# A change to a kernel

A Trainium2 kernel in raw Bass. Each change is traced through the code before it is run; then its result is given, and at the end why.

## The inputs

From the reference program:

~~~python
D_MODEL = 2048
BATCH = 1
SEQ = 256
DEPTH = 1
MIX_WIDTH = D_MODEL
POOL_WINDOWS = (2, 4, 8, 16)
N_POOL_GROUPS = len(POOL_WINDOWS)
POOL_WIDTH = MIX_WIDTH // 2
POOL_GROUP_DIM = POOL_WIDTH // N_POOL_GROUPS
FOURIER_WIDTH = MIX_WIDTH - POOL_WIDTH
N_FOURIER_HEADS = 4
FOURIER_HEAD_DIM = FOURIER_WIDTH // N_FOURIER_HEADS
N_EXPERT_GROUPS = 4
EXPERTS_PER_GROUP = 4
N_EXPERTS = N_EXPERT_GROUPS * EXPERTS_PER_GROUP
TOP_K_IN_GROUP = 2
EXPERT_FF = D_MODEL // 4
RMS_EPS = 1e-6
kernel_name = "hybrid_pool_fourier_hmoe_block"
_drawn_inputs = setup_inputs
def setup_inputs(seed: int = 0) -> dict:
    key = jax.random.key(seed)
    ks = jax.random.split(key, 20)
    f32 = jnp.float32
    nrm = lambda k, shp, fan: jax.random.normal(k, shp, f32) * (fan ** -0.5)
    return {
        "x": jax.random.normal(ks[0], (BATCH, SEQ, D_MODEL), f32),
        "g_mix": 1.0 + 0.02 * jax.random.normal(ks[1], (D_MODEL,), f32),
        "w_in": nrm(ks[2], (D_MODEL, MIX_WIDTH), D_MODEL),
        "w_pool": nrm(ks[3], (N_POOL_GROUPS, POOL_GROUP_DIM, POOL_GROUP_DIM), POOL_GROUP_DIM),
        "pool_scale": 1.0 + 0.02 * jax.random.normal(ks[4], (POOL_WIDTH,), f32),
        "w_fourier": nrm(ks[5], (N_FOURIER_HEADS, FOURIER_HEAD_DIM, FOURIER_HEAD_DIM), FOURIER_HEAD_DIM),
        "w_out": nrm(ks[6], (MIX_WIDTH, D_MODEL), MIX_WIDTH),
        "g_ffn": 1.0 + 0.02 * jax.random.normal(ks[7], (D_MODEL,), f32),
        "w_group_router": nrm(ks[8], (D_MODEL, N_EXPERT_GROUPS), D_MODEL),
        "b_group_router": 0.01 * jax.random.normal(ks[9], (N_EXPERT_GROUPS,), f32),
        "w_expert_router": nrm(ks[10], (D_MODEL, N_EXPERTS), D_MODEL),
        "b_expert_router": 0.01 * jax.random.normal(ks[11], (N_EXPERTS,), f32),
        "w_gate": nrm(ks[12], (N_EXPERTS, D_MODEL, EXPERT_FF), D_MODEL),
        "w_up": nrm(ks[13], (N_EXPERTS, D_MODEL, EXPERT_FF), D_MODEL),
        "w_down": nrm(ks[14], (N_EXPERTS, EXPERT_FF, D_MODEL), EXPERT_FF),
        "g_final": 1.0 + 0.02 * jax.random.normal(ks[15], (D_MODEL,), f32),
    }
def setup_inputs(seed=0):
    import zlib
    import numpy as np
    out = dict(_drawn_inputs(seed))
    spreads = {}
    factors = {'g_mix': 3.026,
     'pool_scale': 3.107,
     'g_ffn': 4.738,
     'b_group_router': 8.0,
     'b_expert_router': 15.216,
     'g_final': 7.556}
    for name, (base, spread) in spreads.items():
        noise = np.random.default_rng([zlib.crc32(name.encode()), seed]).standard_normal(out[name].shape)
        drawn = base * np.exp(spread * noise) if base else spread * noise
        out[name] = __import__('jax').numpy.asarray(drawn.astype(out[name].dtype))
    for name, factor in factors.items():
        out[name] = (out[name] * factor).astype(out[name].dtype)
    return out
~~~

## The kernel

This version passes the check below. Parts that the changes do not touch are left out, as marked.

~~~python
import concourse.bass as bass
from concourse import mybir
from concourse.alu_op_type import AluOpType as ALU
from contextlib import ExitStack
import numpy as np
P = 128
SEQ, D = 256, 2048
TC = SEQ // P
NB, BLK = 4, 512
KPB = BLK // P
KK = D // P
POOL_GROUPS, HEADS, HD = 4, 4, 256
HC = HD // P
WINDOWS = (2, 4, 8, 16)
GROUPS, PER_GROUP = 4, 4
EXPERTS = GROUPS * PER_GROUP
LOGITS = GROUPS + EXPERTS
FF = 512
FC = FF // P
CAP = 64
PAIRS = EXPERTS // 2
EPS = 1e-6
SLOTS = 16
MIX_SLOTS = 8
LATE_SLOTS = 4
SLOT = KPB * BLK
PAIR_SLABS = 2 * 3 * KPB
TURN_PAIRS = 2
TURNS = PAIRS // TURN_PAIRS
LAPS = TURN_PAIRS * PAIR_SLABS // SLOTS
HALF = SLOT // 2
FAR = 1.0e30
C_ID, C_TRI, C_ONES, C_IOTA, C_IDX = 0, P, 2 * P, 3 * P, 3 * P + CAP
C_FULL = C_IDX + EXPERTS
MAX_ROUNDS = SEQ // CAP
C_WIDTH = C_FULL + MAX_ROUNDS - 1
def build(nc, x, g_mix, w_in, w_pool, pool_scale, w_fourier, w_out, g_ffn, w_group_router,
          b_group_router, w_expert_router, b_expert_router, w_gate, w_up, w_down, g_final,
          consts, dft_tokens, dft_channels, pool_windows, out):
    f32, f32r, i32 = mybir.dt.float32, mybir.dt.float32r, mybir.dt.int32
    ACT = mybir.ActivationFunctionType
    AX = mybir.AxisListType
    ctx = ExitStack()
    with ctx:
        def sem(name):
            return ctx.enter_context(nc.semaphore(name))
        def sb(name, shape, dt=f32, where=ctx):
            return where.enter_context(nc.sbuf_tensor(name, shape, dt))
        slot = [sb(f"slot{i}", [P, SLOT]) for i in range(SLOTS - LATE_SLOTS)]
        xs = sb("xs", [P, TC, D])
        u = sb("u", [P, TC, D])
        cst = sb("cst", [P, C_WIDTH])
        group_w = sb("group_w", [P, NB, KPB * GROUPS])
        expert_w = sb("expert_w", [P, NB, KPB * EXPERTS])
        router_w = sb("router_w", [P, KK, LOGITS])
        gmix = sb("gmix", [P, KK])
        gffn = sb("gffn", [P, KK])
        pscale = sb("pscale", [P, POOL_GROUPS * HC])
        bias = sb("bias", [P, LOGITS])
        ssq = sb("ssq", [P, TC, NB])
        rms = sb("rms", [P, TC])
        rinv = sb("rinv", [P, TC])
        rinv2 = sb("rinv2", [P, TC])
        sel = sb("sel", [P, TC, EXPERTS])
        comb = sb("comb", [P, TC, EXPERTS])
        rank = sb("rank", [P, TC, EXPERTS])
        rounds = sb("rounds", [P, 1], i32)
        junk = sb("junk", [P, BLK])
        logit = sb("logit", [P, TC, LOGITS])
        hit = sb("hit", [P, TC, EXPERTS])
        first_group = sb("first_group", [P, TC, GROUPS])
        masked = sb("masked", [P, TC, EXPERTS])
        masked2 = sb("masked2", [P, TC, EXPERTS])
        best = sb("best", [P, TC, EXPERTS])
        second = sb("second", [P, TC, EXPERTS])
        top = sb("top", [P, 4, TC])
# ... lines 77 to 88 left out
        mid = sb("mid", [P, 2, HEADS, HC * SEQ], f32, early)
# ... lines 90 to 99 left out
        gfin = sb("gfin", [P, D])
        bank = [ctx.enter_context(nc.psum_tensor(f"bank{i}", [P, BLK], f32)) for i in range(8)]
        ident, tri = cst[:, C_ID:C_ID + P], cst[:, C_TRI:C_TRI + P]
        bound = cst[:, C_FULL:C_FULL + MAX_ROUNDS - 1]
        ones, iota = cst[:, C_ONES:C_ONES + P], cst[:, C_IOTA:C_IOTA + CAP]
        index = cst[:, C_IDX:C_IDX + EXPERTS]
        x2t = mid[:, 0].rearrange("p h (k c) -> p h k c", k=KPB)
        snap = u[:, :, :].rearrange("p t (k c) -> p t k c", k=KK)
        ab, pooled = mid[:, 0], mid[:, 1]
        pq = u[:, 0, :].rearrange("p (h n) -> p h n", h=HEADS)
        real = u[:, 1, :].rearrange("p (h n) -> p h n", h=HEADS)
        AHEAD = 1
# ... lines 112 to 120 left out
        squares = sem("squares")
        mean_ready = sem("mean_ready")
        root_ready = sem("root_ready")
        rinv_ready = sem("rinv_ready")
# ... lines 125 to 131 left out
        unit_dve = sem("unit_dve")
# ... lines 133 to 135 left out
        x2t_out = sem("x2t_out")
        snapped = sem("snapped")
        x2_squares = sem("x2_squares")
        logits_done = sem("logits_done")
        step = sem("step")
        exp_ready = sem("exp_ready")
        exp_asked = sem("exp_asked")
# ... lines 143 to 155 left out
        scaled = sem("scaled")
        last_squares = sem("last_squares")
        last_mean = sem("last_mean")
        last_root = sem("last_root")
        last_rinv = sem("last_rinv")
        y_pool = sem("y_pool")
        y_act = sem("y_act")
        y_dve = sem("y_dve")
        out_done = sem("out_done")
# ... lines 165 to 169 left out
        HALVES = 2 * NB * NB
        U_AB, U_MEAN, U_PQ, U_WP, U_WF, UNITS = 0, 4, 8, 12, 16, 20
        SWAPS = 14
        GATHER_USE, SCATTER_USE = (0, 1, 2, 5), (3, 4, 6, 7, 8, 9, 10, 11)
        N_COS = SEQ // 2 + 1
        ORDER = [*range(MIX_SLOTS, SLOTS - LATE_SLOTS), *range(MIX_SLOTS), *range(SLOTS - LATE_SLOTS, SLOTS)]
        LOADED = [16 * 2 * NB * NB // MIX_SLOTS] * MIX_SLOTS + [32, 16, 16, 16] + [0] * LATE_SLOTS
        def slot_of(j):
            return ORDER[j % SLOTS]
        def freed(j, turn):
            return AHEAD + turn * LAPS + j // SLOTS + 1
        block = ctx.enter_context(nc.Block())
        @block.sync
        def _(sp):
            for ahead in slot_free:
                sp.sem_inc(ahead, AHEAD)
            def load_x(g):
                sp.dma_start(xs[:, :, g * BLK:(g + 1) * BLK],
                             x.rearrange("(t p) n -> p t n", p=P)[:, :, g * BLK:(g + 1) * BLK]).then_inc(x_in[g], 16)
            def load_slab(w, b, g, before):
                j = b * NB + g
                if before + j >= MIX_SLOTS:
                    sp.wait_ge(lo_ready, 2 * (before + j - MIX_SLOTS) + 2)
                s = j % MIX_SLOTS
                sp.dma_start(slot[s][:].rearrange("p (k n) -> p k n", k=KPB), w[b, g]).then_inc(slot_full[s], 16)
            for b in range(NB):
                for g in range(NB):
                    if b == 0:
                        load_x(g)
                    load_slab(w_in_v, b, g, 0)
            for s, at, view in ((8, 0, dft_tokens.rearrange("(s p) n -> p s n", p=P)),
                                   (8, TC * SEQ, dft_channels.rearrange("(s p) n -> p s n", p=P)),
                                   (9, 0, pool_windows.rearrange("(s p) n -> p s n", p=P)),
                                   (10, 0, w_pool.rearrange("g (s p) n -> p (g s) n", p=P)),
                                   (11, 0, w_fourier.rearrange("g (s p) n -> p (g s) n", p=P))):
                n = view.shape[1] * view.shape[2]
                sp.dma_start(slot[s][:, at:at + n].rearrange("p (k n) -> p k n", k=view.shape[1]),
                             view).then_inc(slot_full[s], 16)
            for b in range(NB):
                for g in range(NB):
                    load_slab(w_out_v, b, g, NB * NB)
            sp.wait_ge(unit_done, UNITS)
            def load_turn(pairs, turn, first=False):
                for j in range(TURN_PAIRS * PAIR_SLABS):
                    i, k = divmod(j, PAIR_SLABS)
                    s = slot_of(j)
                    if k < 4 * NB:
                        e, w = k % 2, (gate_v, up_v)[k % 4 // 2]
                        src = w[bass.ds(pairs + i, 1), e, k // 4]
                    else:
                        src = down_v[bass.ds(pairs + i, 1), k % 2, (k - 4 * NB) // 2]
                    if first and j < SLOTS:
                        if s < MIX_SLOTS:
                            sp.wait_ge(lo_ready, 2 * HALVES - 2 * (MIX_SLOTS - 1 - s))
                        if s >= SLOTS - LATE_SLOTS:
                            sp.wait_ge(half_used, 2 * HALVES)
                    else:
                        sp.wait_ge(slot_free[s], freed(j, turn) - 1)
                    sp.dma_start(slot[s][:], src.rearrange("q p n -> p (q n)")).then_inc(slot_full[s], 16)
            load_turn(0, 0, first=True)
            with sp.Fori(1, TURNS) as q:
                load_turn(q * TURN_PAIRS, q)
            sp.wait_ge(rounds_ready, 1)
            more = sp.value_load(rounds[0:1, 0:1], min_val=1, max_val=MAX_ROUNDS)
            with sp.If(more > 1):
                with sp.Fori(1, more) as r:
                    with sp.Fori(0, TURNS) as q:
                        load_turn(q * TURN_PAIRS, r * TURNS + q)
            for ready, n, t, a, b in ((y_pool, 1, 0, 0, D), (y_act, 1, 1, 0, D // 2), (y_dve, 1, 1, D // 2, D)):
                sp.wait_ge(ready, n)
                sp.dma_start(out[t * P:(t + 1) * P, a:b], u[:, t, a:b]).then_inc(out_done, 16)
            sp.wait_ge(out_done, 48)
        @block.tensor
        def _(pe):
# ... lines 244 to 247 left out
            def turn_x(g):
                pe.wait_ge(x_in[g], 16)
                if g >= 2:
                    pe.wait_ge(h_lo, KPB * (g - 1))
                for k in range(KPB):
                    for t in range(TC):
                        src = xs[:, t, g * BLK:(g + 1) * BLK].rearrange("p (c k) -> p k c", k=KPB)[:, k]
                        dst = bank[4 + (g % 2) * 2 + k // 2][:, (k % 2) * SEQ + t * P:(k % 2) * SEQ + (t + 1) * P]
                        last = nc.tensor.transpose(dst, src, ident)
                last.then_inc(x_turned, 1)
            def half_products(b, g, h, before):
                pe.wait_ge(lo_ready, before + (b * NB + g) * 2 + h + 1)
                for kl in range(2):
                    kk = g * KPB + h * 2 + kl
                    for t in range(TC):
                        dst = bank[2 * (b % 2) + t][:, :]
                        hi_t, lo_t = (m[:, kk, t * P:(t + 1) * P] for m in (tr_hi, tr_lo))
                        hi_w, lo_w = (m[:, h, kl * BLK:(kl + 1) * BLK] for m in (w_hi, w_lo))
                        nc.tensor.matmul(dst, hi_t, hi_w, start=kk == 0, stop=False)
                        nc.tensor.matmul(dst, hi_t, lo_w, start=False, stop=False)
                        last = nc.tensor.matmul(dst, lo_t, hi_w, start=False, stop=kk == KK - 1)
                last.then_inc(half_used, 1)
            turn_x(0)
            for b in range(NB):
                if b >= 2:
                    pe.wait_ge(u_out, b - 1)
                    pe.wait_ge(u_out_act, b - 1)
                for g in range(NB):
                    if b == 0:
                        pe.wait_ge(h_lo, KPB * (g + 1))
                    half_products(b, g, 0, 0)
                    if b == 0 and g + 1 < NB:
                        turn_x(g + 1)
                    half_products(b, g, 1, 0)
            pe.wait_ge(u_out, NB)
            pe.wait_ge(u_out_act, NB)
# ... lines 284 to 329 left out
            def turn_x2(b):
                for t in range(TC):
                    pe.wait_ge(x2_out, TC * b + t + 1)
                    if b:
                        pe.wait_ge(x2t_out, TC * (b - 1) + t + 1)
                    for k in range(KPB):
                        src = xs[:, t, b * BLK:(b + 1) * BLK].rearrange("p (c k) -> p k c", k=KPB)[:, k]
                        last = nc.tensor.transpose(bank[4 + t][:, k * P:(k + 1) * P], src, ident)
                    last.then_inc(x2_turned, 1)
            def logit_products(b):
                for t in range(TC):
                    pe.wait_ge(x2t_out, TC * b + t + 1)
                    for k in range(KPB):
                        last = nc.tensor.matmul(bank[6 + t][:, 0:LOGITS], x2t[:, b % 2 * TC + t, k],
                                                router_w[:, b * KPB + k], start=b == 0 and k == 0,
                                                stop=b == NB - 1 and k == KPB - 1)
                if b == NB - 1:
                    last.then_inc(logits_done, 1)
            pe.wait_ge(unit_dve, 4 * HEADS)
            pe.wait_ge(router_scaled, 1)
            for b in range(NB):
                if b >= 2:
                    pe.wait_ge(x2_out, TC * (b - 1))
                for g in range(NB):
                    for h in range(2):
                        half_products(b, g, h, HALVES)
                    if b and g == 0:
                        turn_x2(b - 1)
                    if b and g == 1:
                        logit_products(b - 1)
            turn_x2(NB - 1)
            logit_products(NB - 1)
            pe.wait_ge(sel_ready, 1)
            for col, parts in ((0, ((tri, 0),)), (1, ((ones, 0), (tri, 1))), (2, ((ones, 0), (ones, 1)))):
                for i, (m, t) in enumerate(parts):
                    last = nc.tensor.matmul(bank[6][:, col * EXPERTS:(col + 1) * EXPERTS], m, sel[:, t],
# ... lines 366 to 371 left out
            def read_out(pair, use):
                pe.wait_ge(swap_free[use % 2], AHEAD + pair * (SWAPS // 2) + use // 2 + 1)
            def bank_free(pair, use):
                pe.wait_ge(swap_free[use % 2], AHEAD + pair * (SWAPS // 2) + use // 2)
            def scatter(pair, j, use):
                t, n = divmod(j, NB)
                bank_free(pair, use)
                nc.tensor.matmul(bank[6 + use % 2][:, :], put_t[:, t * P:(t + 1) * P],
                                 expert_out[:, n * BLK:(n + 1) * BLK], start=True, stop=True).then_inc(swap_full, 1)
            def gather(pair, g):
                use = GATHER_USE[g]
                bank_free(pair, use)
                for k in range(KPB):
                    for t in range(TC):
                        last = nc.tensor.matmul(bank[6 + use % 2][:, k * P:(k + 1) * P], snap[:, t, g * KPB + k],
                                                pick[:, t], start=t == 0, stop=t == TC - 1)
                last.then_inc(swap_full, 1)
            def slab_in(j, turn):
                pe.wait_ge(slot_full[slot_of(j)], turn * (16 * LAPS) + LOADED[slot_of(j)] + 16 * (j // SLOTS + 1))
# ... lines 391 to 455 left out
        def _(act):
# ... lines 457 to 467 left out
            def h_block(g):
                act.wait_ge(x_turned, g + 1)
                for k in range(KPB):
                    kk = g * KPB + k
                    src = bank[4 + (g % 2) * 2 + k // 2][:, (k % 2) * SEQ:(k % 2 + 1) * SEQ]
                    nc.scalar.mul(tr_hi[:, kk], src, gmix[:, kk:kk + 1]).then_inc(h_hi, 1)
            def high_part(b, g, h, before):
                j = b * NB + g
                if h == 0:
                    act.wait_ge(slot_full[j % MIX_SLOTS], 16 * ((before // 2 + j) // MIX_SLOTS + 1))
                if before + 2 * j + h >= 2:
                    act.wait_ge(half_used, before + 2 * j + h - 1)
                nc.scalar.copy(w_hi[:, h], slot[j % MIX_SLOTS][:, h * HALF:(h + 1) * HALF]).then_inc(hi_ready, 1)
            def u_block(b):
                act.wait_ge(rinv_ready, 1)
                act.wait_ge(half_used, 2 * NB * (b + 1))
                nc.scalar.mul(u[:, 0, b * BLK:(b + 1) * BLK], bank[2 * (b % 2)][:, :], rinv[:, 0:1]).then_inc(u_out_act, 1)
            for b in range(NB):
                for g in range(NB):
                    if b == 0:
                        h_block(g)
                    for h in range(2):
                        high_part(b, g, h, 0)
                        if b == 1 and g == 0 and h == 0:
                            for t in range(TC):
                                last = nc.scalar.activation(mid[:, t].rearrange("p h n -> p (h n)"), xs[:, t],
                                                            ACT.Square, accum_out=ssq[:, t, 0:1])
                            last.then_inc(squares, 1)
                            act.wait_ge(mean_ready, 1)
                            nc.scalar.activation(rms[:], rms[:], ACT.Sqrt).then_inc(root_ready, 1)
                    if b and g == 0:
                        u_block(b - 1)
            u_block(NB - 1)
            for h in range(HEADS):
                act.wait_ge(unit_done, U_AB + h + 1)
                nc.scalar.copy(ab[:, h], bank[h][:, :]).then_inc(unit_act, 1)
            for h in range(HEADS):
                act.wait_ge(unit_done, U_PQ + h + 1)
# ... lines 506 to 512 left out
            for h in range(HEADS):
                act.wait_ge(unit_done, U_WF + h + 1)
                m = (POOL_GROUPS + h) * HC
                nc.scalar.copy(tr_hi[:, m:m + HC].rearrange("p c n -> p (c n)"), bank[h][:, :]).then_inc(unit_act, 1)
            def turned_block(b):
                for t in range(TC):
                    act.wait_ge(x2_turned, TC * b + t + 1)
                    nc.scalar.copy(x2t[:, b % 2 * TC + t].rearrange("p k c -> p (k c)"), bank[4 + t][:, :]).then_inc(x2t_out, 1)
            def square_block(b):
                for t in range(TC):
                    act.wait_ge(x2_out, TC * b + t + 1)
                    if b or t:
                        act.wait_ge(x2_squares, TC * b + t)
                    nc.scalar.activation(junk[:], xs[:, t, b * BLK:(b + 1) * BLK], ACT.Square,
                                         accum_out=ssq[:, t, b:b + 1]).then_inc(x2_squares, 1)
# ... lines 528 to 534 left out
                        square_block(b - 1)
            square_block(NB - 1)
            turned_block(NB - 1)
            act.wait_ge(logits_done, 1)
            act.dma_start(gfin[:], g_final.unsqueeze(0).to_broadcast([P, D])).then_inc(gfin_in, 16)
            act.wait_ge(exp_asked, 1)
            nc.scalar.activation(rms[:], rms[:], ACT.Sqrt).then_inc(exp_ready, 1)
            act.wait_ge(exp_asked, 2)
            nc.scalar.activation(exps[:], to_exp[:], ACT.Exp).then_inc(exp_ready, 1)
            act.wait_ge(rounds_ready, 1)
            more = act.value_load(rounds[0:1, 0:1], min_val=1, max_val=MAX_ROUNDS)
# ... lines 546 to 568 left out
            for j in range(TC * NB):
# ... lines 570 to 572 left out
                    act.wait_ge(last_squares, j)
                nc.scalar.activation(junk[:], xs[:, t, n * BLK:(n + 1) * BLK], ACT.Square,
                                     accum_out=ssq[:, t, n:n + 1]).then_inc(last_squares, 1)
                if j in (NB, 2 * NB - 1):
                    t = j // NB if j > NB else 0
                    act.wait_ge(last_mean, t + 1)
                    nc.scalar.activation(rms[:, t:t + 1], rms[:, t:t + 1], ACT.Sqrt).then_inc(last_root, 1)
            act.wait_ge(last_rinv, TC)
            act.wait_ge(scaled, NB + 2)
            nc.scalar.mul(u[:, 1, 0:D // 2], u[:, 1, 0:D // 2], rinv[:, 1:2]).then_inc(y_act, 1)
        @block.gpsimd
        def _(pool):
            pool.wait_ge(logits_done, 1)
            nc.gpsimd.memset(expert_out[:], 0.0).then_inc(zeroed, 1)
            nc.gpsimd.memset(put_t[:], 0.0).then_inc(zeroed, 1)
            pool.wait_ge(rounds_ready, 1)
            more = pool.value_load(rounds[0:1, 0:1], min_val=1, max_val=MAX_ROUNDS)
            pool.wait_ge(gfin_in, 16)
            for j in range(NB + 2):
                t, n = divmod(j, NB)
                pool.wait_ge(swap_free[j % 2], AHEAD + more * PAIRS * (SWAPS // 2) + j // 2 + 1)
                cols = slice(n * BLK, (n + 1) * BLK)
                nc.gpsimd.tensor_tensor(u[:, t, cols], xs[:, t, cols], gfin[:, cols], ALU.mult).then_inc(scaled, 1)
            pool.wait_ge(last_rinv, 1)
            pool.wait_ge(scaled, NB)
            nc.gpsimd.tensor_scalar(u[:, 0], u[:, 0], rinv[:, 0:1], None, ALU.mult).then_inc(y_pool, 1)
        @block.vector
        def _(dve):
            dve.sem_inc(rank_moved, AHEAD)
            steps = [0]
            def link(instruction):
                steps[0] += 1
                instruction.then_inc(step, 1)
                dve.wait_ge(step, steps[0])
            def h_block(g):
                for k in range(KPB):
                    kk = g * KPB + k
                    dve.wait_ge(h_hi, (kk // 2 + 1) * 2)
                    src = bank[4 + (g % 2) * 2 + k // 2][:, (k % 2) * SEQ:(k % 2 + 1) * SEQ]
                    nc.vector.scalar_tensor_tensor(out=tr_lo[:, kk], in0=src, scalar=gmix[:, kk:kk + 1],
                                                   in1=tr_hi[:, kk].bitcast(f32), op0=ALU.mult,
                                                   op1=ALU.subtract).then_inc(h_lo, 1)
            def low_part(b, g, h, before):
                j = b * NB + g
                dve.wait_ge(hi_ready, before + 2 * j + h + 1)
                nc.vector.tensor_tensor(w_lo[:, h], slot[j % MIX_SLOTS][:, h * HALF:(h + 1) * HALF],
                                        w_hi[:, h].bitcast(f32), ALU.subtract).then_inc(lo_ready, 1)
            def u_block(b):
                dve.wait_ge(half_used, 2 * NB * (b + 1))
                nc.vector.tensor_scalar(u[:, 1, b * BLK:(b + 1) * BLK], bank[2 * (b % 2) + 1][:, :],
                                        rinv[:, 1:2], None, ALU.mult).then_inc(u_out, 1)
            dve.wait_ge(first_in, 16 * 2)
            for b in range(NB):
                for g in range(NB):
                    if b == 0:
                        h_block(g)
                    for h in range(2):
                        low_part(b, g, h, 0)
                        if b == 1 and g == 0 and h == 0:
                            dve.wait_ge(squares, 1)
                            nc.vector.tensor_scalar(rms[:], ssq[:, :, 0], 1.0 / D, EPS, ALU.mult, ALU.add).then_inc(mean_ready, 1)
                            dve.wait_ge(root_ready, 1)
                            nc.vector.reciprocal(rinv[:], rms[:]).then_inc(rinv_ready, 1)
                            dve.wait_ge(rinv_ready, 1)
                    if b and g == 0:
                        u_block(b - 1)
            u_block(NB - 1)
            dve.wait_ge(small_in, 16 * 6)
            for w, first, n in ((group_w, 0, GROUPS), (expert_w, GROUPS, EXPERTS)):
                last = nc.vector.tensor_tensor(router_w[:, :, first:first + n],
                                               w[:].rearrange("p g (k n) -> p (g k) n", n=n),
                                               gffn[:].unsqueeze(2).to_broadcast([P, KK, n]), ALU.mult)
# ... lines 645 to 671 left out
            def x2_block(b):
                dve.wait_ge(half_used, HALVES + 2 * NB * (b + 1))
                for t in range(TC):
                    cols = xs[:, t, b * BLK:(b + 1) * BLK]
                    nc.vector.tensor_tensor(cols, bank[2 * (b % 2) + t][:, :], cols, ALU.add).then_inc(x2_out, 1)
            def snap_block(b):
                for t in range(TC):
                    dve.wait_ge(x2_out, TC * b + t + 1)
                    nc.vector.tensor_copy(snap[:, t, b * KPB:(b + 1) * KPB],
                                          xs[:, t, b * BLK:(b + 1) * BLK].rearrange("p (c k) -> p k c", k=KPB)).then_inc(snapped, 1)
# ... lines 682 to 690 left out
            snap_block(NB - 1)
            def wide(row, n):
                return row.unsqueeze(2).to_broadcast([P, TC, n])
            def first_max(values, n, row, mask):
                idx = index[:, EXPERTS - n:].unsqueeze(1).to_broadcast([P, TC, n])
                link(nc.vector.tensor_reduce(top[:, row], values, AX.X, ALU.max))
                link(nc.vector.tensor_tensor(hit[:, :, 0:n], values, wide(top[:, row], n), ALU.is_equal))
                link(nc.vector.tensor_tensor(hit[:, :, 0:n], hit[:, :, 0:n], idx, ALU.mult))
                link(nc.vector.tensor_reduce(top[:, 3], hit[:, :, 0:n], AX.X, ALU.min))
                link(nc.vector.tensor_tensor(mask, idx, wide(top[:, 3], n), ALU.is_equal))
            dve.wait_ge(x2_squares, TC * NB)
            link(nc.vector.tensor_reduce(rms[:], ssq[:], AX.X, ALU.add))
            nc.vector.tensor_scalar(rms[:], rms[:], 1.0 / D, EPS, ALU.mult, ALU.add).then_inc(exp_asked, 1)
            dve.wait_ge(exp_ready, 1)
            link(nc.vector.reciprocal(rinv2[:], rms[:]))
            dve.wait_ge(logits_done, 1)
            for t in range(TC):
                last = nc.vector.scalar_tensor_tensor(out=logit[:, t], in0=bank[6 + t][:, 0:LOGITS], scalar=rinv2[:, t:t + 1],
                                                      in1=bias[:], op0=ALU.mult, op1=ALU.add)
            link(last)
            of_group, of_expert = logit[:, :, 0:GROUPS], logit[:, :, GROUPS:LOGITS]
            first_max(of_group, GROUPS, 0, first_group[:])
            nc.vector.tensor_tensor(to_exp[:, :, 0:GROUPS], of_group, wide(top[:, 0], GROUPS), ALU.subtract)
            link(nc.vector.tensor_scalar(first_group[:], first_group[:], FAR, -FAR, ALU.mult, ALU.add))
            link(nc.vector.tensor_tensor(masked[:].rearrange("p t (g e) -> p t g e", g=GROUPS),
                                         of_expert.rearrange("p t (g e) -> p t g e", g=GROUPS),
                                         first_group[:].unsqueeze(3).to_broadcast([P, TC, GROUPS, PER_GROUP]), ALU.add))
            first_max(masked[:], EXPERTS, 1, best[:])
            link(nc.vector.scalar_tensor_tensor(out=masked2[:], in0=best[:], scalar=-2.0 * FAR, in1=masked[:],
                                                op0=ALU.mult, op1=ALU.add))
            first_max(masked2[:], EXPERTS, 2, second[:])
            nc.vector.tensor_tensor(to_exp[:, :, GROUPS], top[:, 2], top[:, 1], ALU.subtract).then_inc(exp_asked, 1)
            nc.vector.tensor_tensor(sel[:], best[:], second[:], ALU.add).then_inc(sel_ready, 1)
            dve.wait_ge(exp_ready, 2)
# ... lines 725 to 732 left out
            dve.wait_ge(ranks_done, 1)
            link(nc.vector.tensor_reduce(fullest[:], bank[6][:, 2 * EXPERTS:3 * EXPERTS], AX.X, ALU.max))
            link(nc.vector.tensor_scalar(over[:, 0:MAX_ROUNDS - 1], bound, fullest[:, 0:1], None, ALU.is_lt))
            link(nc.vector.tensor_reduce(over[:, MAX_ROUNDS - 1:MAX_ROUNDS], over[:, 0:MAX_ROUNDS - 1], AX.X, ALU.add))
            link(nc.vector.tensor_tensor(rank[:].rearrange("p t e -> p (t e)"), bank[6][:, 0:2 * EXPERTS],
                                         sel[:].rearrange("p t e -> p (t e)"), ALU.mult))
            link(nc.vector.tensor_scalar(rank[:], rank[:], -1.0, None, ALU.add))
            nc.vector.tensor_scalar(rounds[:], over[:, MAX_ROUNDS - 1:MAX_ROUNDS], 1.0, None, ALU.add).then_inc(rounds_ready, 1)
            dve.wait_ge(rounds_ready, 1)
            more = dve.value_load(rounds[0:1, 0:1], min_val=1, max_val=MAX_ROUNDS)
            def add_block(pair, j, use):
                t, n = divmod(j, NB)
                dve.wait_ge(swap_full, pair * SWAPS + use + 1)
                cols = xs[:, t, n * BLK:(n + 1) * BLK]
                nc.vector.tensor_tensor(cols, bank[6 + use % 2][:, :], cols, ALU.add).then_inc(swap_free[use % 2], 1)
            def x2_written(pair):
                for i in range(2):
                    dve.wait_ge(swap_free[i], AHEAD + pair * (SWAPS // 2))
# ... lines 751 to 782 left out
            def norm(t, part):
                if part == 0:
                    dve.wait_ge(last_squares, NB * (t + 1))
                    link(nc.vector.tensor_reduce(rms[:, t:t + 1], ssq[:, t], AX.X, ALU.add))
                    nc.vector.tensor_scalar(rms[:, t:t + 1], rms[:, t:t + 1], 1.0 / D, EPS, ALU.mult, ALU.add).then_inc(last_mean, 1)
                else:
                    dve.wait_ge(last_root, t + 1)
                    nc.vector.reciprocal(rinv[:, t:t + 1], rms[:, t:t + 1]).then_inc(last_rinv, 1)
# ... lines 791 to 802 left out
def tables():
    consts = np.zeros((P, C_WIDTH), np.float32)
    consts[:, C_ID:C_ID + P] = np.eye(P)
    consts[:, C_TRI:C_TRI + P] = np.triu(np.ones((P, P)))
    consts[:, C_ONES:C_ONES + P] = 1.0
    consts[:, C_IOTA:C_IOTA + CAP] = np.arange(CAP)
    consts[:, C_IDX:C_IDX + EXPERTS] = np.arange(EXPERTS) - EXPERTS
    consts[:, C_FULL:] = CAP * np.arange(1, MAX_ROUNDS)
    angle = 2.0 * np.pi / SEQ * (np.outer(np.arange(SEQ), np.arange(SEQ)) % SEQ)
    half = SEQ // 2
    dft_tokens = np.concatenate([np.cos(angle[:, :half + 1]), np.sin(angle[:, 1:half])], 1) / np.sqrt(SEQ)
# ... lines 814 to 825 left out
_INS = ["x", "g_mix", "w_in", "w_pool", "pool_scale", "w_fourier", "w_out", "g_ffn", "w_group_router",
        "b_group_router", "w_expert_router", "b_expert_router", "w_gate", "w_up", "w_down", "g_final"]
def kernel(**inputs):
# ... lines 829 to 835 left out
    for name, a in given.items():
        arrays[f"in_{name}"] = a
        args.append(nc.dram_tensor(f"in_{name}", a.shape, mybir.dt.from_np(a.dtype), kind="ExternalInput").ap())
    args.append(nc.dram_tensor("out_y", (SEQ, D), mybir.dt.float32, kind="ExternalOutput").ap())
# ... lines 840 to 843 left out
~~~

## The check

Each version is built for the chip and then run in the instruction-level simulator with its race detector on. The run must end, and the outputs must be finite and agree with the reference within bounds. A version can fail by a data race, a semaphore race, a deadlock, NaN or inf, wrong values, a read of memory that it has not written, or a refusal by the build. The simulator fills memory that was never written with NaN and refuses most reads of bytes that still belong to an earlier tile. The race detector takes semaphore waits and drains, with what follows from them, as order. Queue order serves between TensorE's matmuls and transposes, except in the row-tile case below; on another engine it does not order a compute instruction's write after an earlier compute instruction's read, whatever the distance. It also counts as data races, when nothing orders them, two engines on one PSUM bank and 32-partition quadrant, reads included; two matmuls from different row tiles of one tiling mode into one bank and quadrant; and two Pool instructions in which different Q7 cores both read or both write the same 16 partitions, the cores being counted from each operand's start partition. A wait on an engine's compute instruction covers its earlier compute instructions. Most reads of SBUF or PSUM bytes last written under another tensor's name are refused, padding included.

## Change 1, to the kernel above

~~~diff
--- before.py
+++ after.py
@@ -33,7 +33,9 @@
 C_ID, C_TRI, C_ONES, C_IOTA, C_IDX = 0, P, 2 * P, 3 * P, 3 * P + CAP
 C_FULL = C_IDX + EXPERTS
 MAX_ROUNDS = SEQ // CAP
-C_WIDTH = C_FULL + MAX_ROUNDS - 1
+C_SUM = C_FULL + MAX_ROUNDS - 1
+TILE = 32
+C_WIDTH = C_SUM + LOGITS
 def build(nc, x, g_mix, w_in, w_pool, pool_scale, w_fourier, w_out, g_ffn, w_group_router,
           b_group_router, w_expert_router, b_expert_router, w_gate, w_up, w_down, g_final,
           consts, dft_tokens, dft_channels, pool_windows, out):
@@ -52,7 +54,8 @@
         cst = sb("cst", [P, C_WIDTH])
         group_w = sb("group_w", [P, NB, KPB * GROUPS])
         expert_w = sb("expert_w", [P, NB, KPB * EXPERTS])
-        router_w = sb("router_w", [P, KK, LOGITS])
+        router_w = sb("router_w", [P, KK, TILE])
+        tiles = sb("tiles", [P, SEQ])
         gmix = sb("gmix", [P, KK])
         gffn = sb("gffn", [P, KK])
         pscale = sb("pscale", [P, POOL_GROUPS * HC])
@@ -68,7 +71,7 @@
         junk = sb("junk", [P, BLK])
         logit = sb("logit", [P, TC, LOGITS])
         hit = sb("hit", [P, TC, EXPERTS])
-        first_group = sb("first_group", [P, TC, GROUPS])
+        other_group = sb("other_group", [P, TC, GROUPS])
         masked = sb("masked", [P, TC, EXPERTS])
         masked2 = sb("masked2", [P, TC, EXPERTS])
         best = sb("best", [P, TC, EXPERTS])
@@ -100,10 +103,11 @@
         gfin = sb("gfin", [P, D])
         bank = [ctx.enter_context(nc.psum_tensor(f"bank{i}", [P, BLK], f32)) for i in range(8)]
         ident, tri = cst[:, C_ID:C_ID + P], cst[:, C_TRI:C_TRI + P]
+        tile_sum = cst[:, C_SUM:C_SUM + LOGITS]
         bound = cst[:, C_FULL:C_FULL + MAX_ROUNDS - 1]
         ones, iota = cst[:, C_ONES:C_ONES + P], cst[:, C_IOTA:C_IOTA + CAP]
         index = cst[:, C_IDX:C_IDX + EXPERTS]
-        x2t = mid[:, 0].rearrange("p h (k c) -> p h k c", k=KPB)
+        x2t = mid[:, 0].rearrange("p h n -> p (h n)").rearrange("p (b k n) -> p b k n", b=2, k=KPB)
         snap = u[:, :, :].rearrange("p t (k c) -> p t k c", k=KK)
         ab, pooled = mid[:, 0], mid[:, 1]
         pq = u[:, 0, :].rearrange("p (h n) -> p h n", h=HEADS)
@@ -136,6 +140,8 @@
         x2t_out = sem("x2t_out")
         snapped = sem("snapped")
         x2_squares = sem("x2_squares")
+        tiles_done = sem("tiles_done")
+        tiles_out = sem("tiles_out")
         logits_done = sem("logits_done")
         step = sem("step")
         exp_ready = sem("exp_ready")
@@ -158,7 +164,6 @@
         last_mean = sem("last_mean")
         last_root = sem("last_root")
         last_rinv = sem("last_rinv")
-        y_pool = sem("y_pool")
         y_act = sem("y_act")
         y_dve = sem("y_dve")
         out_done = sem("out_done")
@@ -192,10 +197,11 @@
                     sp.wait_ge(lo_ready, 2 * (before + j - MIX_SLOTS) + 2)
                 s = j % MIX_SLOTS
                 sp.dma_start(slot[s][:].rearrange("p (k n) -> p k n", k=KPB), w[b, g]).then_inc(slot_full[s], 16)
+            load_x(0)
             for b in range(NB):
                 for g in range(NB):
-                    if b == 0:
-                        load_x(g)
+                    if b == 0 and g + 1 < NB:
+                        load_x(g + 1)
                     load_slab(w_in_v, b, g, 0)
             for s, at, view in ((8, 0, dft_tokens.rearrange("(s p) n -> p s n", p=P)),
                                    (8, TC * SEQ, dft_channels.rearrange("(s p) n -> p s n", p=P)),
@@ -235,7 +241,7 @@
                 with sp.Fori(1, more) as r:
                     with sp.Fori(0, TURNS) as q:
                         load_turn(q * TURN_PAIRS, r * TURNS + q)
-            for ready, n, t, a, b in ((y_pool, 1, 0, 0, D), (y_act, 1, 1, 0, D // 2), (y_dve, 1, 1, D // 2, D)):
+            for ready, n, t, a, b in ((y_act, 1, 0, 0, D), (y_dve, 1, 1, D // 2, D), (y_act, 2, 1, 0, D // 2)):
                 sp.wait_ge(ready, n)
                 sp.dma_start(out[t * P:(t + 1) * P, a:b], u[:, t, a:b]).then_inc(out_done, 16)
             sp.wait_ge(out_done, 48)
@@ -268,6 +274,7 @@
                         last = nc.tensor.matmul(dst, lo_t, hi_w, start=False, stop=kk == KK - 1)
                 last.then_inc(half_used, 1)
             turn_x(0)
+            turn_x(1)
             for b in range(NB):
                 if b >= 2:
                     pe.wait_ge(u_out, b - 1)
@@ -276,8 +283,8 @@
                     if b == 0:
                         pe.wait_ge(h_lo, KPB * (g + 1))
                     half_products(b, g, 0, 0)
-                    if b == 0 and g + 1 < NB:
-                        turn_x(g + 1)
+                    if b == 0 and g + 2 < NB:
+                        turn_x(g + 2)
                     half_products(b, g, 1, 0)
             pe.wait_ge(u_out, NB)
             pe.wait_ge(u_out_act, NB)
@@ -337,20 +344,19 @@
                         last = nc.tensor.transpose(bank[4 + t][:, k * P:(k + 1) * P], src, ident)
                     last.then_inc(x2_turned, 1)
             def logit_products(b):
-                for t in range(TC):
-                    pe.wait_ge(x2t_out, TC * b + t + 1)
-                    for k in range(KPB):
-                        last = nc.tensor.matmul(bank[6 + t][:, 0:LOGITS], x2t[:, b % 2 * TC + t, k],
-                                                router_w[:, b * KPB + k], start=b == 0 and k == 0,
-                                                stop=b == NB - 1 and k == KPB - 1)
+                pe.wait_ge(x2t_out, TC * (b + 1))
+                for k in range(KPB):
+                    last = nc.tensor.matmul(bank[6][k * TILE:(k + 1) * TILE, 0:SEQ], router_w[:, b * KPB + k],
+                                            x2t[:, b % 2, k], start=b == 0, stop=b == NB - 1)
                 if b == NB - 1:
-                    last.then_inc(logits_done, 1)
-            pe.wait_ge(unit_dve, 4 * HEADS)
+                    last.then_inc(tiles_done, 1)
             pe.wait_ge(router_scaled, 1)
             for b in range(NB):
                 if b >= 2:
                     pe.wait_ge(x2_out, TC * (b - 1))
                 for g in range(NB):
+                    if b == 0:
+                        pe.wait_ge(unit_dve, 2 * POOL_GROUPS + HEADS + (0, 0, HEADS // 2, HEADS)[g])
                     for h in range(2):
                         half_products(b, g, h, HALVES)
                     if b and g == 0:
@@ -359,6 +365,11 @@
                         logit_products(b - 1)
             turn_x2(NB - 1)
             logit_products(NB - 1)
+            pe.wait_ge(tiles_out, 1)
+            for t in range(TC):
+                last = nc.tensor.matmul(bank[7][:, t * LOGITS:(t + 1) * LOGITS], tiles[:, t * P:(t + 1) * P], tile_sum,
+                                        start=True, stop=True)
+            last.then_inc(logits_done, 1)
             pe.wait_ge(sel_ready, 1)
             for col, parts in ((0, ((tri, 0),)), (1, ((ones, 0), (tri, 1))), (2, ((ones, 0), (ones, 1)))):
                 for i, (m, t) in enumerate(parts):
@@ -488,14 +499,14 @@
                         h_block(g)
                     for h in range(2):
                         high_part(b, g, h, 0)
-                        if b == 1 and g == 0 and h == 0:
-                            for t in range(TC):
-                                last = nc.scalar.activation(mid[:, t].rearrange("p h n -> p (h n)"), xs[:, t],
-                                                            ACT.Square, accum_out=ssq[:, t, 0:1])
-                            last.then_inc(squares, 1)
-                            act.wait_ge(mean_ready, 1)
-                            nc.scalar.activation(rms[:], rms[:], ACT.Sqrt).then_inc(root_ready, 1)
-                    if b and g == 0:
+                    if b == 1 and g < TC:
+                        nc.scalar.activation(mid[:, g].rearrange("p h n -> p (h n)"), xs[:, g], ACT.Square,
+                                             accum_out=ssq[:, g, 0:1]).then_inc(squares, 1)
+                    if b == 1 and g == TC:
+                        act.wait_ge(mean_ready, 1)
+                        nc.scalar.activation(rms[:], rms[:], ACT.Sqrt).then_inc(root_ready, 1)
+                        u_block(0)
+                    if b >= 2 and g == 0:
                         u_block(b - 1)
             u_block(NB - 1)
             for h in range(HEADS):
@@ -517,7 +528,8 @@
             def turned_block(b):
                 for t in range(TC):
                     act.wait_ge(x2_turned, TC * b + t + 1)
-                    nc.scalar.copy(x2t[:, b % 2 * TC + t].rearrange("p k c -> p (k c)"), bank[4 + t][:, :]).then_inc(x2t_out, 1)
+                    nc.scalar.copy(x2t[:, b % 2, :, t * P:(t + 1) * P],
+                                   bank[4 + t][:, :].rearrange("p (k c) -> p k c", k=KPB)).then_inc(x2t_out, 1)
             def square_block(b):
                 for t in range(TC):
                     act.wait_ge(x2_out, TC * b + t + 1)
@@ -573,13 +585,14 @@
                     act.wait_ge(last_squares, j)
                 nc.scalar.activation(junk[:], xs[:, t, n * BLK:(n + 1) * BLK], ACT.Square,
                                      accum_out=ssq[:, t, n:n + 1]).then_inc(last_squares, 1)
-                if j in (NB, 2 * NB - 1):
-                    t = j // NB if j > NB else 0
+                if j == NB + 1 or j == TC * NB - 1:
+                    t = j // NB if j > NB + 1 else 0
                     act.wait_ge(last_mean, t + 1)
                     nc.scalar.activation(rms[:, t:t + 1], rms[:, t:t + 1], ACT.Sqrt).then_inc(last_root, 1)
-            act.wait_ge(last_rinv, TC)
-            act.wait_ge(scaled, NB + 2)
-            nc.scalar.mul(u[:, 1, 0:D // 2], u[:, 1, 0:D // 2], rinv[:, 1:2]).then_inc(y_act, 1)
+                    act.wait_ge(last_rinv, t + 1)
+                    act.wait_ge(scaled, NB + t * 2)
+                    cols = slice(0, D // (t + 1))
+                    nc.scalar.mul(u[:, t, cols], u[:, t, cols], rinv[:, t:t + 1]).then_inc(y_act, 1)
         @block.gpsimd
         def _(pool):
             pool.wait_ge(logits_done, 1)
@@ -593,9 +606,6 @@
                 pool.wait_ge(swap_free[j % 2], AHEAD + more * PAIRS * (SWAPS // 2) + j // 2 + 1)
                 cols = slice(n * BLK, (n + 1) * BLK)
                 nc.gpsimd.tensor_tensor(u[:, t, cols], xs[:, t, cols], gfin[:, cols], ALU.mult).then_inc(scaled, 1)
-            pool.wait_ge(last_rinv, 1)
-            pool.wait_ge(scaled, NB)
-            nc.gpsimd.tensor_scalar(u[:, 0], u[:, 0], rinv[:, 0:1], None, ALU.mult).then_inc(y_pool, 1)
         @block.vector
         def _(dve):
             dve.sem_inc(rank_moved, AHEAD)
@@ -628,16 +638,19 @@
                         h_block(g)
                     for h in range(2):
                         low_part(b, g, h, 0)
-                        if b == 1 and g == 0 and h == 0:
-                            dve.wait_ge(squares, 1)
-                            nc.vector.tensor_scalar(rms[:], ssq[:, :, 0], 1.0 / D, EPS, ALU.mult, ALU.add).then_inc(mean_ready, 1)
-                            dve.wait_ge(root_ready, 1)
-                            nc.vector.reciprocal(rinv[:], rms[:]).then_inc(rinv_ready, 1)
-                            dve.wait_ge(rinv_ready, 1)
-                    if b and g == 0:
+                    if b == 1 and g == TC - 1:
+                        dve.wait_ge(squares, TC)
+                        nc.vector.tensor_scalar(rms[:], ssq[:, :, 0], 1.0 / D, EPS, ALU.mult, ALU.add).then_inc(mean_ready, 1)
+                    if b == 1 and g == TC:
+                        dve.wait_ge(root_ready, 1)
+                        nc.vector.reciprocal(rinv[:], rms[:]).then_inc(rinv_ready, 1)
+                        dve.wait_ge(rinv_ready, 1)
+                        u_block(0)
+                    if b >= 2 and g == 0:
                         u_block(b - 1)
             u_block(NB - 1)
             dve.wait_ge(small_in, 16 * 6)
+            nc.vector.memset(router_w[:, :, LOGITS:TILE], 0.0)
             for w, first, n in ((group_w, 0, GROUPS), (expert_w, GROUPS, EXPERTS)):
                 last = nc.vector.tensor_tensor(router_w[:, :, first:first + n],
                                                w[:].rearrange("p g (k n) -> p (g k) n", n=n),
@@ -691,30 +704,36 @@
             snap_block(NB - 1)
             def wide(row, n):
                 return row.unsqueeze(2).to_broadcast([P, TC, n])
-            def first_max(values, n, row, mask):
-                idx = index[:, EXPERTS - n:].unsqueeze(1).to_broadcast([P, TC, n])
+            def first_max(values, n, row, mask, op=ALU.is_equal):
+                idx = index[:, EXPERTS - n:]
                 link(nc.vector.tensor_reduce(top[:, row], values, AX.X, ALU.max))
-                link(nc.vector.tensor_tensor(hit[:, :, 0:n], values, wide(top[:, row], n), ALU.is_equal))
-                link(nc.vector.tensor_tensor(hit[:, :, 0:n], hit[:, :, 0:n], idx, ALU.mult))
+                for t in range(TC):
+                    last = nc.vector.scalar_tensor_tensor(out=hit[:, t, 0:n], in0=values[:, t], scalar=top[:, row, t:t + 1],
+                                                          in1=idx, op0=ALU.is_equal, op1=ALU.mult)
+                link(last)
                 link(nc.vector.tensor_reduce(top[:, 3], hit[:, :, 0:n], AX.X, ALU.min))
-                link(nc.vector.tensor_tensor(mask, idx, wide(top[:, 3], n), ALU.is_equal))
+                link(nc.vector.tensor_tensor(mask, idx.unsqueeze(1).to_broadcast([P, TC, n]), wide(top[:, 3], n), op))
             dve.wait_ge(x2_squares, TC * NB)
             link(nc.vector.tensor_reduce(rms[:], ssq[:], AX.X, ALU.add))
             nc.vector.tensor_scalar(rms[:], rms[:], 1.0 / D, EPS, ALU.mult, ALU.add).then_inc(exp_asked, 1)
             dve.wait_ge(exp_ready, 1)
             link(nc.vector.reciprocal(rinv2[:], rms[:]))
+            dve.wait_ge(tiles_done, 1)
+            nc.vector.tensor_copy(tiles[:], bank[6][:, 0:SEQ]).then_inc(tiles_out, 1)
             dve.wait_ge(logits_done, 1)
             for t in range(TC):
-                last = nc.vector.scalar_tensor_tensor(out=logit[:, t], in0=bank[6 + t][:, 0:LOGITS], scalar=rinv2[:, t:t + 1],
-                                                      in1=bias[:], op0=ALU.mult, op1=ALU.add)
+                last = nc.vector.scalar_tensor_tensor(out=logit[:, t], in0=bank[7][:, t * LOGITS:(t + 1) * LOGITS],
+                                                      scalar=rinv2[:, t:t + 1], in1=bias[:], op0=ALU.mult, op1=ALU.add)
             link(last)
             of_group, of_expert = logit[:, :, 0:GROUPS], logit[:, :, GROUPS:LOGITS]
-            first_max(of_group, GROUPS, 0, first_group[:])
+            first_max(of_group, GROUPS, 0, other_group[:], ALU.not_equal)
             nc.vector.tensor_tensor(to_exp[:, :, 0:GROUPS], of_group, wide(top[:, 0], GROUPS), ALU.subtract)
-            link(nc.vector.tensor_scalar(first_group[:], first_group[:], FAR, -FAR, ALU.mult, ALU.add))
-            link(nc.vector.tensor_tensor(masked[:].rearrange("p t (g e) -> p t g e", g=GROUPS),
-                                         of_expert.rearrange("p t (g e) -> p t g e", g=GROUPS),
-                                         first_group[:].unsqueeze(3).to_broadcast([P, TC, GROUPS, PER_GROUP]), ALU.add))
+            for t in range(TC):
+                last = nc.vector.scalar_tensor_tensor(
+                    out=masked[:, t].rearrange("p (g e) -> p g e", g=GROUPS),
+                    in0=other_group[:, t].unsqueeze(2).to_broadcast([P, GROUPS, PER_GROUP]), scalar=-FAR,
+                    in1=of_expert[:, t].rearrange("p (g e) -> p g e", g=GROUPS), op0=ALU.mult, op1=ALU.add)
+            link(last)
             first_max(masked[:], EXPERTS, 1, best[:])
             link(nc.vector.scalar_tensor_tensor(out=masked2[:], in0=best[:], scalar=-2.0 * FAR, in1=masked[:],
                                                 op0=ALU.mult, op1=ALU.add))
@@ -733,10 +752,9 @@
             dve.wait_ge(ranks_done, 1)
             link(nc.vector.tensor_reduce(fullest[:], bank[6][:, 2 * EXPERTS:3 * EXPERTS], AX.X, ALU.max))
             link(nc.vector.tensor_scalar(over[:, 0:MAX_ROUNDS - 1], bound, fullest[:, 0:1], None, ALU.is_lt))
+            nc.vector.tensor_tensor(rank[:].rearrange("p t e -> p (t e)"), bank[6][:, 0:2 * EXPERTS],
+                                    sel[:].rearrange("p t e -> p (t e)"), ALU.mult)
             link(nc.vector.tensor_reduce(over[:, MAX_ROUNDS - 1:MAX_ROUNDS], over[:, 0:MAX_ROUNDS - 1], AX.X, ALU.add))
-            link(nc.vector.tensor_tensor(rank[:].rearrange("p t e -> p (t e)"), bank[6][:, 0:2 * EXPERTS],
-                                         sel[:].rearrange("p t e -> p (t e)"), ALU.mult))
-            link(nc.vector.tensor_scalar(rank[:], rank[:], -1.0, None, ALU.add))
             nc.vector.tensor_scalar(rounds[:], over[:, MAX_ROUNDS - 1:MAX_ROUNDS], 1.0, None, ALU.add).then_inc(rounds_ready, 1)
             dve.wait_ge(rounds_ready, 1)
             more = dve.value_load(rounds[0:1, 0:1], min_val=1, max_val=MAX_ROUNDS)
@@ -805,9 +823,11 @@
     consts[:, C_ID:C_ID + P] = np.eye(P)
     consts[:, C_TRI:C_TRI + P] = np.triu(np.ones((P, P)))
     consts[:, C_ONES:C_ONES + P] = 1.0
-    consts[:, C_IOTA:C_IOTA + CAP] = np.arange(CAP)
+    consts[:, C_IOTA:C_IOTA + CAP] = np.arange(1, CAP + 1)
     consts[:, C_IDX:C_IDX + EXPERTS] = np.arange(EXPERTS) - EXPERTS
-    consts[:, C_FULL:] = CAP * np.arange(1, MAX_ROUNDS)
+    consts[:, C_FULL:C_FULL + MAX_ROUNDS - 1] = CAP * np.arange(1, MAX_ROUNDS)
+    for k in range(P // TILE):
+        consts[k * TILE:k * TILE + LOGITS, C_SUM:] = np.eye(LOGITS)
     angle = 2.0 * np.pi / SEQ * (np.outer(np.arange(SEQ), np.arange(SEQ)) % SEQ)
     half = SEQ // 2
     dft_tokens = np.concatenate([np.cos(angle[:, :half + 1]), np.sin(angle[:, 1:half])], 1) / np.sqrt(SEQ)
~~~

### Trace

1. The diff in order.
   - Constants: `C_SUM` = 467, `TILE` = 32, `C_WIDTH` = 487.
   - `router_w` grows to [P,16,32]; `tiles` [P,256] is new; `first_group` becomes `other_group`.
   - `x2t` is viewed as [P,2,4,256].
   - New semaphores `tiles_done` and `tiles_out`; `y_pool` goes.
   - SP loads x one block earlier; the output order changes.
   - PE: `turn_x(1)` moves up; logits go to four 32-partition strips of bank 6, then are summed into bank 7; the `unit_dve` wait is staged.
   - ACT and DVE: squares and `u_block(0)` move within b = 1; the tail scales `u[:,0]` on ACT instead of Pool.
   - DVE: `router_w` padding, `first_max` and masking fused, rank no longer lowered by 1.
   - Tables: iota starts at 1; stacked identities are added.

2. Space. `router_w` adds 16*12*4 = 768 B, `tiles` 1024 B, `cst` 80 B: 1872 B. Allocations at the `early` lines are left out, so the total cannot be formed; growth is small.

3. x loads and transposes. SP issues x0, x1, slab 0, x2, slab 1, x3; none waits, since `before + j >= MIX_SLOTS` starts at j = 8. PE runs `turn_x(0)` into banks 4,5 and `turn_x(1)` into 6,7, waiting `x_in`. `turn_x(2)` follows half (0,0,0) and waits `h_lo` 4; `turn_x(3)` follows (0,1,0) and waits 8. Does `h_lo` 4 cover ACT's reads of banks 4,5? DVE waits `h_hi` for both k of a bank before reading, so yes. Halves of g = 2 need `h_lo` 12, fed by `turn_x(2)`, already issued. No cycle.

4. Squares in b = 1. ACT issues high parts (1,0,*), square t = 0, high parts (1,1,*), square t = 1, high parts (1,2,*), then waits `mean_ready`. DVE issues low parts (1,1,*), waits `squares` 2, writes the mean, issues low parts (1,2,*), then waits `root_ready`. Could this lock? High part (1,2,1) needs `half_used` 12, that is halves 0 to 11. Half 11 needs `lo_ready` 12, which DVE gives before its squares wait. ACT then reaches Sqrt, DVE the reciprocal, and ACT's `u_block(0)` gets `rinv_ready`. PE in b = 1 writes banks 2,3 and waits `u_out` 1 only at b = 2. Banks 0 and 1 are read by ACT and DVE respectively. The xs rows read by Square were all landed: ACT passed `x_turned` 4, behind which stand the PE waits on `x_in`.

5. Staged wait: 12, 12, 14, 16 for g = 0..3. Chunks 0–7 are pool groups, 8–11 heads 0,1, and 12–15 heads 2,3, agreeing with `m = (POOL_GROUPS + h) * HC`. But `half_products(0, 0, 0, HALVES)` writes banks 0 and 1, while ACT's last unit copy reads `bank[h]`. Does 12 release a bank still being read? The same half waits `lo_ready` 33. That comes from a low part that waited `hi_ready` 33, from an ACT high part. The printed WF copies precede `turned_block`, and the high-part loop of the second matrix ends just above `square_block(NB - 1)`, so its signal covers those copies.

6. For DVE the unit code and the second low-part loop are left out. The printed order places the unit gap (before `x2_block`) ahead of the gap before `snap_block(NB - 1)`, where the loop's tail stands. If the low parts are there, `lo_ready` 33 covers DVE's bank reads too. This rests partly on omitted lines. Later banks are under the full 16 at g = 3, before `turn_x2(0)` and bank 6.

7. Logit strips. Output is `bank[6][k * TILE:(k + 1) * TILE, 0:SEQ]`, stationary [128,32], moving [128,256], one KiB per partition in one bank. Starts 0, 32, 64, 96 are legal column tiles; contraction is 128 rows, so there are no different row tiles. Does `start=b == 0` by strip k = 1 clear strip 0? The Trainium skill's PSUM page gives the zero region as bank times the quadrants written, so each strip clears only its own. b = 1, 2, 3 accumulate.

8. Who writes the operands? The memset fills `router_w` columns 20–31, two tensor_tensor fill 0–19, and PE waits `router_scaled`, covering the earlier memset on the same engine. `turned_block` writes `x2t[:, b % 2, :, t * P:...]` as [P,4,128] from a bank viewed [P,4,128]; `x2t_out` reaches 2(b+1) before the product. Buffer reuse: `turn_x2(2)` is issued after `logit_products(1)`, itself after product 0, and `x2_turned` covers those reads. The last round needs `x2t_out` 8, from `turned_block(3)`.

9. Sum. DVE copies all 128 rows after `tiles_done`; PE waits `tiles_out`; each token gets the sum over k of rows 32k+l through the identities. Padding rows are zero on both sides. The two `start=True` matmuls in bank 7 use disjoint columns and accumulate nothing further, so the second clear loses no data. The 40 columns are read after `logits_done`. Rank matmuls enter bank 6 after `sel_ready`, issued by DVE long after the copy.

10. `first_max`. The per-t op reads `top[:, row, t:t + 1]` after a link, and `link(last)` covers both t. (equal)*index gives the first maximum as the minimum, as before. `not_equal` yields 1 for other groups; times -FAR plus logits gives -1e30 or the logit unchanged, equal to the old pair of ops. `to_exp` and `masked` are separate tensors; no overwritten read is unlinked.

11. Rank. Unselected is now 0 and selected 1..; iota is 1..64, so 0 still matches nothing and 1 meets column 0. The next round would subtract 64 either way, giving -64 or 1. The matching code (`run_pair`) is left out; a comparison with iota alone is unaffected. The rank write stands before the linked reduce on the same engine, whose wait covers it.

12. Tail. ACT at j = 5: `last_mean` 1 needs `last_squares` 4, already issued; Sqrt; `last_rinv` 1; `scaled` 4; multiply of all 2048 columns. At j = 7: `last_mean` 2 needs 8 squares, all issued; `scaled` 6; columns 0–1023. Could ACT's new stop at j = 5 lock? It would if DVE called `norm(1, 0)`, needing 8 squares, before `norm(0, 1)`. The call order is left out; part 1 of t = 0 before t = 1 is the plain reading. Pool's six products wait `swap_free` and `gfin_in`. SP stores row block 0 at `y_act` 1, the DVE half at `y_dve` 1, and the ACT half at `y_act` 2; `out_done` 48 matches three stores.

13. Weighing. No printed line shows a fault. The riskiest new access is the early write of banks 0 and 1 under `unit_dve` 12; it is closed by `pe.wait_ge(lo_ready, before + (b * NB + g) * 2 + h + 1)`. Residual risk lies in the omitted DVE orders of steps 6 and 12. The forecast is a pass.

Verdict before the run: it passes the check (chance of passing: 82 in 100).

### Result

The version deadlocked.

~~~text
DeadlockException: Deadlock detected!
simulate(): machine quiescent with 36 timeline(s) still parked — deadlock:
  core 0 I-163: parked on SemWait { wait: SyncWait { sync_type: semaphore, id: 124, ant_name: Some("slot_free8"), wait_mode: sem_ge_imm, wait_value: Some(2), wait_reg: None }, receive_overhead_ns: 0 }
  core 0 I-1689: parked on SemWait { wait: SyncWait { sync_type: semaphore, id: 161, ant_name: Some("tiles_out"), wait_mode: sem_ge_imm, wait_value: Some(1), wait_reg: None }, receive_overhead_ns: 29 }
  core 0 I-2499: parked on SemWait { wait: SyncWait { sync_type: semaphore, id: 162, ant_name: Some("logits_done"), wait_mode: sem_ge_imm, wait_value: Some(1), wait_reg: None }, receive_overhead_ns: 4 }
  core 0 I-2660: parked on SemWait { wait: SyncWait { sync_type: semaphore, id: 162, ant_name: Some("logits_done"), wait_mode: sem_ge_imm, wait_value: Some(1), wait_reg: None }, receive_overhead_ns: 35 }
[cut]
~~~

## Trying a fix

The message shows one instruction parked on `tiles_out` at 1 (I-1689, the PE wait before the summing matmuls) and two on `logits_done` at 1 (I-2499 and I-2660, the ACT and Pool waits). I-163 is SP on `slot_free8`, downstream. The rest is cut; the code places DVE at `dve.wait_ge(exp_ready, 1)`. That increment is ACT's Sqrt, which stands behind `act.wait_ge(logits_done, 1)`. The change makes `logits_done` follow `tiles_out`, and DVE issues its `tiles` copy only after the `exp_ready` wait: a cycle DVE, ACT, PE, DVE. One repair is to issue the copy before that wait. Moving ACT's wait instead could let the `gfin` DMA or Sqrt run under weaker order; the copy needs only `tiles_done`, so moving it is the narrower cure.

~~~diff
--- before.py
+++ after.py
@@ -717,8 +717,8 @@
             link(nc.vector.tensor_reduce(rms[:], ssq[:], AX.X, ALU.add))
             nc.vector.tensor_scalar(rms[:], rms[:], 1.0 / D, EPS, ALU.mult, ALU.add).then_inc(exp_asked, 1)
+            dve.wait_ge(tiles_done, 1)
+            nc.vector.tensor_copy(tiles[:], bank[6][:, 0:SEQ]).then_inc(tiles_out, 1)
             dve.wait_ge(exp_ready, 1)
             link(nc.vector.reciprocal(rinv2[:], rms[:]))
-            dve.wait_ge(tiles_done, 1)
-            nc.vector.tensor_copy(tiles[:], bank[6][:, 0:SEQ]).then_inc(tiles_out, 1)
             dve.wait_ge(logits_done, 1)
             for t in range(TC):
~~~

`tiles_done` needs only `x2t_out` 8, from `turned_block(NB - 1)`, which ACT issues before its `logits_done` wait. DVE then signals `tiles_out`, PE gives `logits_done`, ACT runs Sqrt, and DVE passes `exp_ready`. No count, buffer or space changes, and `rms` is untouched by the copy. The remaining risk is what the deadlock hid: the left-out order of `norm` calls against ACT's new stop at j = 5, and left-out readers of the shifted `rank`. A pass is likely. Chance of passing: 86 in 100.

The patched version passed the check.

The run confirms that the cycle is gone; the patched version was not run on a chip. The patch cures the fault. It puts the `rinv2` reciprocal after the copy, which adds no order that matters: ACT's Sqrt, on which the reciprocal waits, stands behind `logits_done`, and that now follows the copy. The reason given against moving ACT's wait is too strong: Sqrt could stand before ACT's `logits_done` wait, ordered by `exp_asked`, with the `gfin` DMA left behind it.

## Why change 1 failed

The rule is in the code: each engine's waits hold its later instructions. Before the change PE raised `logits_done` straight after the logit products, with no DVE step between, so the same ACT order was safe. A chip would hang too (not run); the Trainium skill's page on debugging hangs lists an unsatisfiable set of semaphore waits as a cause.

The trace in hindsight. Step 9 went wrong. It wrote "DVE copies all 128 rows after `tiles_done`; PE waits `tiles_out`" and checked data, banks and zero regions, but never asked what DVE must pass before that copy. Both the DVE lines just above it and the unchanged ACT lines are printed, so the cycle could be closed on paper; no step visited ACT's order there.

Step 13's claim that no printed line shows a fault is therefore false. Its residual risks, steps 6 and 12, lie elsewhere, and the patched version passed with them unchanged. Step 5 also called `lo_ready` 33 cover for the early bank writes from the order of printed fragments, though the second high-part loop is left out; step 6's hedge applies there too. The pass agrees with its conclusion but does not show which wait gives the order.

To carry over. When a change makes an existing semaphore's increment depend on a new step of another engine, list everything that engine must pass before that step, and check that none of it comes from an instruction queued behind a wait for that same increment, unchanged lines included.
